# A change to a kernel

A Trainium2 kernel in Tile. Each change is traced through the code before it is run; then its result is given, and at the end why.

## The inputs

From the reference program:

~~~python
D_MODEL = 2048
BATCH = 1
SEQ = 256
DEPTH = 1
N_MIXERS = 3
N_HEADS = 16
HEAD_DIM = D_MODEL // N_HEADS
D_FF = 4 * D_MODEL
CONV_WIDTH = 31
MOBA_BLOCK = 256
MOBA_TOPK = 3
MOBA_Q_CHUNK = 16
FOX_Q_BLOCK = 128
NORM_EPS = 1e-6
NEG_INF = -1e30
LAYER_MIXERS = tuple(i % N_MIXERS for i in range(DEPTH))
N_CONV = LAYER_MIXERS.count(0)
N_MOBA = LAYER_MIXERS.count(1)
N_FOX = LAYER_MIXERS.count(2)
HEAD_DIM_2 = 128
N_HEADS_A = D_MODEL // 256
N_KV_A = max(1, N_HEADS_A // 4)
N_HEADS_B = D_MODEL // 256
GRID_W = 64
NA_ROWS = 8
NA_COLS = 16
Q_BLOCK = 128
ROPE_THETA = 10000.0
ROPE_AXIS_DIM = HEAD_DIM_2 // 2
D_FF_2 = -(-(8 * D_MODEL) // (3 * 256)) * 256
IN_SPLITS = (
    N_HEADS_A * HEAD_DIM_2,
    N_KV_A * HEAD_DIM_2,
    N_KV_A * HEAD_DIM_2,
    N_HEADS_B * HEAD_DIM_2,
    N_HEADS_B * HEAD_DIM_2,
    N_HEADS_B * HEAD_DIM_2,
    D_MODEL,
    D_MODEL,
)
D_IN = sum(IN_SPLITS)
_drawn_inputs = setup_inputs
def setup_inputs(seed=0):
    out = dict(first_inputs(seed))
    for name, value in second_inputs(seed + 1).items():
        if name != "x":
            out[name + "_2"] = value
    return out
def setup_inputs(seed=0):
    import zlib
    import numpy as np
    out = dict(_drawn_inputs(seed))
    spreads = {}
    factors = {'norm1_g': 4.596,
     'norm2_g': 3.33,
     'conv_b_in': 4.764,
     'conv_ln_g': 4.229,
     'conv_ln_b': 4.739,
     'conv_b_out': 2.927,
     'b_ada_2': 5.749,
     'norm1_w_2': 8.0,
     'q_norm_w_2': 8.0,
     'k_norm_w_2': 8.0,
     'nat_rpb_2': 51.242,
     'norm2_w_2': 6.909,
     'conv_dw_b': 3.667}
    for name, (base, spread) in spreads.items():
        noise = np.random.default_rng([zlib.crc32(name.encode()), seed]).standard_normal(out[name].shape)
        drawn = base * np.exp(spread * noise) if base else spread * noise
        out[name] = jnp.asarray(drawn.astype(out[name].dtype))
    for name, factor in factors.items():
        out[name] = (out[name] * factor).astype(out[name].dtype)
    return out
~~~

## The kernel

This version passes the check below. Parts that the changes do not touch are left out, as marked.

~~~python
import math
from contextlib import ExitStack, contextmanager
import numpy as np
import concourse.bass as bass
import concourse.tile as tile
from concourse import mybir
F32 = mybir.dt.float32
F32R = mybir.dt.float32r
AF = mybir.ActivationFunctionType
ALU = mybir.AluOpType
AX = mybir.AxisListType
P = 128
D = 2048
KB = D // P
S = 256
HD = 128
GRID_W = 64
NA_ROWS = 8
NA_COLS = 16
CONV_W = 31
D_FF = 8192
D_FF2 = 5632
EPS = 1e-6
SCALE = HD ** -0.5
FF_GROUPS = (16, 14, 14)
AHEAD = 1
CONV_PACE = 1.1
LN_STEPS = 6
WOUT_PACE = 1.2
MLP_PACE = 0.64
MERGE_PACE = 1.5
FFN_PACE = 0.18
QKV_PACE = 0.3
EARLY = 6
SLICES = 8
NATIVE = (8, 11, 14)
PE_CONV = (4, 10, 14, 15)
POOL_CONV = (1, 3, 5, 7, 9, 12)
NPROD = 8
NU = 7
PAD = 4
TAPS = 8
POOL_TAPS = 8
LAG = 2
RING = 6
QKV_ORDER = [8, 9, 10, 11, *range(8)] + [b + i for i in range(8) for b in (12, 20, 28)]
_VEC = [
    ("c", 16), ("c_2", 16), ("norm1_g", 16), ("norm2_g", 16), ("mod_b", 96),
    ("conv_b_in", 32), ("conv_dw_b", 16), ("conv_ln_g", 16), ("conv_ln_b", 16),
    ("conv_b_out", 16), ("norm1_w_2", 16), ("norm2_w_2", 16), ("b_ada_2", 96),
    ("final_w_2", 16), ("q_norm_w_2", 1), ("k_norm_w_2", 1), ("conv_dw_w", 16 * CONV_W),
    ("conv_pe_w", 32 * len(PE_CONV)),
]
VOFF = {}
_o = 0
for _n, _w in _VEC:
    VOFF[_n] = _o
    _o += _w
NVEC = _o
C_ID, C_COS, C_SIN, C_ROT, C_FLIP, C_MASK, C_REP, NCONST = 0, 128, 384, 640, 768, 896, 960, 992
class Builder:
    def __init__(self, ctx, tc, a):
        self.tc, self.nc, self.a = tc, tc.nc, a
        pool = lambda n, b, **k: ctx.enter_context(tc.tile_pool(name=n, bufs=b, **k))
        self.big = pool("big", 1)
        self.wp = pool("wp", 4)
        self.sp = pool("sp", 4)
        self.tp = pool("tp", 8)
        self.ps = pool("ps", 5, space=bass.MemoryType.PSUM)
        self.n = 0
# ... lines 71 to 73 left out
        self.between = None
        self.plan, self.ahead = self.weights(), []
    @contextmanager
    def in_order(self):
        block = self.nc.cur_bb.bb.instructions
        n = len(block)
        yield
        last = {}
        for i in block[n:]:
            if i.engine in last:
                self.tc.add_manual_dep(
                    i, last[i.engine],
                    mybir.DependencyInfo(mybir.DependencyClass.NoSync, mybir.DependencyReason.DATA),
                    reason="in_order")
            last[i.engine] = i.name
    def nm(self, s):
        self.n += 1
        return f"{s}_{self.n}"
    def t1(self, w=S):
        return self.tp.tile([P, w], F32, tag="t1", name=self.nm("t1"))
    def t2(self):
        return self.tp.tile([P, 2, S], F32, tag="t2", bufs=2, name=self.nm("t2"))
    def small(self, w=16):
        return self.tp.tile([P, w], F32, tag="sm", bufs=4, name=self.nm("sm"))
    def keep(self, shape, name):
        return self.big.tile(shape, F32, tag=name, name=name)
    def mmps(self):
        return self.ps.tile([P, 2 * S], F32, tag="mm", name=self.nm("mm"))
    def aux(self):
        return self.ps.tile([P, 2 * S], F32, tag="aux", bufs=3, name=self.nm("aux"))
    def vec(self, name, i=0, n=1):
        o = VOFF[name] + i
        return self.vecs[:, o:o + n]
    def split(self, hi, lo, src):
        self.nc.scalar.copy(hi, src)
        self.nc.vector.tensor_tensor(out=lo, in0=src, in1=hi, op=ALU.subtract)
    def weights(self):
        a = self.a
        out = []
        for j in range(EARLY, 16):
            out += [(a["conv_in"][16 + j], 16, j not in NATIVE), (a["conv_in"][j], 16)]
        out += [(a["conv_out"][j], 16) for j in range(16)]
        for g in range(4):
            out += [(a["w1"][g * 16 + j], 16) for j in range(16)]
            out += [(a["w2"][j][:, g * D:(g + 1) * D], 16) for j in range(16)]
        out += [(a["win"][b], 16) for b in QKV_ORDER]
        out += [(a["win"][b], 16) for b in (36, 52)]
        for j in range(16):
            if j < 15:
                out += [(a["win"][b + j + 1], 16) for b in (36, 52)]
            out.append((a["oab"][j], 16))
        out += [(a["wout"][j], 16) for j in range(16)]
        f0 = 0
        for n in FF_GROUPS:
            out += [((a["wg"] if j % 2 == 0 else a["wu"])[f0 + j // 2], 16) for j in range(2 * n)]
            out += [(a["wd"][j][:, f0 * P:(f0 + n) * P], n) for j in range(16)]
            f0 += n
        return out
    def take(self):
        while self.plan and len(self.ahead) <= AHEAD:
            self.ahead.append(self.load_w(*self.plan.pop(0)))
        return self.ahead.pop(0)
    def load_w(self, src, nk=16, parted=True):
        w = self.wp.tile([P, nk, P], F32, tag="wf", name=self.nm("wf"))
        self.nc.sync.dma_start(out=w, in_=src.rearrange("p (k c) -> p k c", c=P))
        if not parted:
            return w
        parts = []
        for k0 in range(0, nk, 8):
            n = min(8, nk - k0)
            wh = self.sp.tile([P, n, P], F32R, tag="wh", name=self.nm("wh"))
            wl = self.sp.tile([P, n, P], F32R, tag="wl", name=self.nm("wl"))
            self.nc.scalar.copy(wh, w[:, k0:k0 + n, :])
            if self.between:
                self.between()
            self.nc.vector.tensor_tensor(out=wl, in0=w[:, k0:k0 + n, :], in1=wh, op=ALU.subtract)
            parts.append((wh, wl))
        return parts
    def mm(self, ps, w, k, x, first, last):
        wh, wl = w[k // 8]
        h, l = wh[:, k % 8, :], wl[:, k % 8, :]
        full = x.rearrange("p a t -> p (a t)")
        def main():
            self.nc.tensor.matmul(ps, lhsT=h, rhs=full, start=first, stop=last, skip_group_check=True)
        def corr():
            self.nc.tensor.matmul(ps[:, :S], lhsT=l, rhs=x[:, 0, :], start=False, stop=False, skip_group_check=True)
        if last:
            corr()
            main()
        else:
            main()
            corr()
    def mm_one(self, w, x, nk):
        ps = self.mmps()
        for k in range(nk):
            wh, wl = w[k // 8]
            h, l = wh[:, k % 8, :], wl[:, k % 8, :]
            for i, (a, b) in enumerate(((h, 0), (h, 1), (l, 0))):
                self.nc.tensor.matmul(ps[:, :S], lhsT=a, rhs=x[:, k, b], start=(k == 0 and i == 0),
                                      stop=(k == nk - 1 and i == 2))
        return ps
    def mm_group(self, ws, x, ks, xs=None):
        xs = xs or ks
        pss = [self.mmps() for _ in ws]
        for i, (k, kx) in enumerate(zip(ks, xs)):
            for ps, w in zip(pss, ws):
                self.mm(ps, w, k, x[:, kx], i == 0, i == len(ks) - 1)
        return pss
    def linear(self, n, x, nk, evict, step=None, lead=3):
        j = 0
        while j < n:
            g = lead if j == 0 else 1
            g = min(g, n - j)
            ws = [self.take() for i in range(g)]
            pss = self.mm_group(ws, x, list(range(nk)))
            for i in range(g):
                evict(j + i, pss[i])
                if step:
                    step()
            j += g
    def total(self, ps, bias=None, out=None):
        nc = self.nc
        tb = self.t1()
        s = self.t1() if out is None else out
        if bias is None:
            nc.scalar.copy(tb, ps[:, S:])
        else:
            nc.scalar.activation(tb, ps[:, S:], AF.Identity, bias=bias)
        nc.vector.tensor_tensor(out=s, in0=ps[:, :S], in1=tb, op=ALU.add)
        return s
    def mod_part(self, src, part, cvec, bias, out):
        nc = self.nc
        H = D // 2
        red = self.small()
        for half in range(2):
            acc = self.wp.tile([P, H], F32, tag="acc", bufs=1, name=self.nm("acc"))
            c0 = part * D + half * H
            for k in range(0, KB, 2):
                w = self.wp.tile([P, 2, H], F32, tag="wf", name=self.nm("wm"))
                nc.sync.dma_start(out=w, in_=src[k * P:(k + 2) * P, c0:c0 + H].rearrange("(k p) c -> p k c", p=P))
                for i in range(2):
                    if k + i == 0:
                        nc.vector.tensor_scalar_mul(acc, w[:, 0], cvec[:, 0:1])
                    else:
                        nc.vector.scalar_tensor_tensor(out=acc, in0=w[:, i], scalar=cvec[:, k + i:k + i + 1], in1=acc,
                                                       op0=ALU.mult, op1=ALU.add)
                yield
            for g in range(2):
                tr = self.aux()
                for j in range(4):
                    nc.tensor.transpose(tr[:, j * P:(j + 1) * P], acc[:, (4 * g + j) * P:(4 * g + j + 1) * P],
                                        self.ident)
                nc.vector.tensor_reduce(out=red[:, 8 * half + 4 * g:8 * half + 4 * g + 4],
                                        in_=tr.rearrange("p (j k) -> p j k", k=P), op=ALU.add, axis=AX.X)
        nc.vector.tensor_add(out=out, in0=red, in1=bias)
        yield
    def mod_part_pe(self, src, part, cpad, bias, out):
        nc = self.nc
        row = self.aux()
        for k in range(KB):
            w = self.wp.tile([P, D], F32, tag="wf", name=self.nm("wm"))
            nc.sync.dma_start(out=w, in_=src[k * P:(k + 1) * P, part * D:(part + 1) * D])
            for j in range(4):
                nc.tensor.matmul(row[32 * j:32 * j + 32, :], lhsT=cpad[:, k], rhs=w[:, j * 512:(j + 1) * 512],
                                 start=(k == 0), stop=(k == KB - 1), skip_group_check=True)
            yield
        rows = self.t2().rearrange("p a t -> p (a t)")
        nc.scalar.copy(rows, row)
        tr = self.aux()
        for b in range(4):
            nc.tensor.transpose(tr[:, b * P:(b + 1) * P], rows[:, b * P:(b + 1) * P], self.ident)
        nc.vector.tensor_tensor(out=out.rearrange("p (j b) -> p j b", j=4),
                                in0=tr.rearrange("p (b j c) -> p j b c", b=4, j=4)[:, :, :, 0],
                                in1=bias.rearrange("p (j b) -> p j b", j=4), op=ALU.add)
        yield
    def run(self, gen):
        for _ in gen:
            pass
    def pace(self, rate, wait=0):
        self.rate, self.due = rate, -wait * rate
    def step(self, n=None):
        self.due += self.rate if n is None else n
        while self.due >= 1 and self.jobs:
            self.due -= 1
            while self.jobs:
                try:
                    next(self.jobs[0])
                    break
                except StopIteration:
                    self.jobs.pop(0)
        if not self.jobs:
            self.due = 0.0
    def flush(self):
        while self.jobs:
            self.step(1)
    def advance(self):
        for g in list(self.stages):
            try:
                next(g)
            except StopIteration:
                self.stages.remove(g)
    def rstd(self, ps, out=None):
        nc = self.nc
        v, y, t = self.t1(), self.t1(), self.t1()
        nc.scalar.activation(y, ps, AF.Abs_reciprocal_sqrt, bias=self.eps)
        nc.vector.tensor_scalar_add(v, ps, EPS)
        nc.vector.tensor_tensor(out=t, in0=y, in1=y, op=ALU.mult)
        nc.vector.scalar_tensor_tensor(out=t, in0=t, scalar=-0.5, in1=v, op0=ALU.mult, op1=ALU.mult)
        r = self.t1() if out is None else out
        nc.vector.scalar_tensor_tensor(out=r, in0=t, scalar=1.5, in1=y, op0=ALU.add, op1=ALU.mult)
        return r
    def warm_rsqrt(self, src):
        d = self.small(1)
        self.nc.scalar.activation(d, src, AF.Abs_reciprocal_sqrt, scale=0.0, bias=self.eps)
    def square_sum(self, ps, src, j):
        nc = self.nc
        if j == 0:
            self.sqs = self.tp.tile([P, S], F32, tag="sqs", bufs=1, name=self.nm("sqs"))
            nc.scalar.activation(self.sqs, src, AF.Square)
            return
        sq = self.t1()
        nc.scalar.activation(sq, src, AF.Square)
        if j < KB - 1:
            nc.vector.tensor_tensor(out=self.sqs, in0=self.sqs, in1=sq, op=ALU.add)
        if j == KB - 2:
            nc.tensor.matmul(ps, lhsT=self.ones_d, rhs=self.sqs, start=True, stop=False)
        if j == KB - 1:
            nc.tensor.matmul(ps, lhsT=self.ones_d, rhs=sq, start=False, stop=True)
    def sq_into(self, ps, src, first, last, ones=None):
        sq = self.t1()
        self.nc.scalar.activation(sq, src, AF.Square)
        self.nc.tensor.matmul(ps, lhsT=self.ones_d if ones is None else ones, rhs=sq, start=first, stop=last)
    def norm_to(self, dst, ps, a, b):
        nc = self.nc
        r = self.rstd(ps)
        for kb in range(KB):
            h = self.t1()
            nc.vector.scalar_tensor_tensor(out=h, in0=self.x[:, kb], scalar=a[:, kb:kb + 1], in1=r,
                                           op0=ALU.mult, op1=ALU.mult)
            nc.scalar.activation(dst[:, kb, 0], h, AF.Identity, bias=b[:, kb:kb + 1])
            nc.vector.scalar_tensor_tensor(out=dst[:, kb, 1], in0=h, scalar=b[:, kb:kb + 1], in1=dst[:, kb, 0],
                                           op0=ALU.add, op1=ALU.subtract)
    def gain(self, name, sc, g):
        t = self.keep([P, 16], name)
        self.nc.vector.scalar_tensor_tensor(out=t, in0=sc, scalar=1.0, in1=g, op0=ALU.add, op1=ALU.mult)
        return t
    def actHL(self, tag):
        return self.big.tile([P, KB, 2, S], F32R, tag=tag, name=self.nm(tag))
    def head_norm_rope(self, q, w):
        nc = self.nc
        ps = self.aux()
# ... lines 325 to 335 left out
    def tokens_first(self, v, out):
        nc = self.nc
        tr = self.aux()
        for kb in range(2):
            nc.tensor.transpose(tr[:, kb * P:(kb + 1) * P], v[:, kb * P:(kb + 1) * P], self.ident)
        nc.scalar.copy(out, tr[:, :S])
    def attend(self, q, k, v, dst, bias=None):
# ... lines 343 to 369 left out
        for kb in range(2):
# ... lines 371 to 376 left out
        for kb in range(2):
            nc.tensor.matmul(o[:, :S], lhsT=v[:, kb * P:(kb + 1) * P], rhs=pt[:, kb], start=(kb == 0), stop=(kb == 1))
        self.split(dst[:, 0], dst[:, 1], o[:, :S])
    def build(self):
        nc, a = self.nc, self.a
        pinned = ExitStack()
        pinned.enter_context(self.in_order())
        vecs = self.vecs = self.keep([P, NVEC], "vecs")
        const = self.keep([P, NCONST], "const")
# ... lines 386 to 393 left out
        mask = const[:, C_MASK:C_MASK + GRID_W]
        self.ones_d = self.keep([P, P], "ones_d")
        nc.vector.memset(self.ones_d, 1.0 / D)
        self.eps = self.keep([P, 1], "eps")
        nc.vector.memset(self.eps, EPS)
# ... lines 399 to 411 left out
        def mod_job_pe(i):
            return self.mod_part_pe(a["mod_w"], i - 2, cpad, self.vec("mod_b", i * 16, 16), mod(0, i))
        def mod_job(b, i):
            return self.mod_part(a["mod_w"] if b == 0 else a["w_ada"], i if b else i - 2, sc[:, b * 16:(b + 1) * 16],
                                 self.vec("mod_b" if b == 0 else "b_ada_2", i * 16, 16), mod(b, i))
        SH1, SC1, G1, SH2, SC2, G2 = range(6)
        front = self.big.tile([P, 2 * KB * S], F32, tag="uHL", name="front")
# ... lines 419 to 421 left out
        slots = self.big.tile([P, 4, D], F32, tag="m", name="slots")
        ring = [slots[:, n] for n in range(4)]
        ring += [front[:, KB * S + n * D:KB * S + (n + 1) * D] for n in range(RING - 4)]
        KS = KB // SLICES
        W = KS * P
        def load_mod(n):
            if n < 4 * SLICES:
                nc.sync.dma_start(out=ring[n % RING], in_=a["mod_a"][n // 4, n % 4])
        def load_early(s):
            out = []
            for c0, n in ((0, 8), (8, 4)):
                w = self.wp.tile([P, n * W], F32, tag="wf", name=self.nm("we"))
                nc.sync.dma_start(out=w, in_=a["cin0"][s][:, c0 * W:(c0 + n) * W])
                out += [w[:, q * W:(q + 4) * W] for q in range(0, n, 4)]
            return out
        def mod_slice(s):
            row = self.aux()
            for g in range(4):
                for i in range(4):
                    nc.tensor.matmul(row[32 * i:32 * i + 32, :], lhsT=cpad[:, 4 * g + i],
                                     rhs=ring[(4 * s + g) % RING][:, i * 512:(i + 1) * 512], start=(g == 0),
                                     stop=(g == 3), skip_group_check=True)
                load_mod(4 * s + g + RING)
            rows = self.t2().rearrange("p a t -> p (a t)")
            nc.scalar.copy(rows, row)
            return rows
        def scaled(s):
            for kb in range(s * KS, (s + 1) * KS):
                nc.vector.tensor_tensor(out=xn[:, kb], in0=x[:, kb], in1=r, op=ALU.mult)
        def h_slice(s, rows):
            tr = self.aux()
            for b in range(4):
                nc.tensor.matmul(tr[:, b:b + 1], lhsT=rows[:, b * P:(b + 1) * P], rhs=sel, start=(b == 0),
                                 stop=(b == 3), skip_group_check=True)
            k0 = s * KS
            scl, shf, av = mod(0, SC1)[:, k0:k0 + KS], mod(0, SH1)[:, k0:k0 + KS], a1[:, k0:k0 + KS]
            nc.vector.tensor_tensor(out=scl, in0=tr[:, :KS], in1=self.vec("mod_b", SC1 * 16 + k0, KS), op=ALU.add)
            nc.vector.scalar_tensor_tensor(out=av, in0=scl, scalar=1.0, in1=self.vec("norm1_g", k0, KS),
                                           op0=ALU.add, op1=ALU.mult)
            nc.vector.tensor_tensor(out=shf, in0=tr[:, KS:2 * KS], in1=self.vec("mod_b", SH1 * 16 + k0, KS),
                                    op=ALU.add)
            for kb in range(k0, k0 + KS):
                nc.scalar.activation(xn[:, kb], xn[:, kb], AF.Identity, scale=a1[:, kb:kb + 1],
                                     bias=mod(0, SH1)[:, kb:kb + 1])
                self.split(h[:, kb, 0], h[:, kb, 1], xn[:, kb])
        def split_early(w):
            wh = self.sp.tile([P, 4, KS, P], F32R, tag="wh", name=self.nm("wh"))
            wl = self.sp.tile([P, 4, KS, P], F32R, tag="wl", name=self.nm("wl"))
            self.split(wh.rearrange("p c k n -> p (c k n)"), wl.rearrange("p c k n -> p (c k n)"), w)
            return wh, wl
        def early(s, q, part, cs=range(4)):
            wh, wl = part
            for c in cs:
                i, half = divmod(4 * q + c, 2)
                dst = pairs[i][:, half * S:(half + 1) * S]
                for kk in range(KS):
                    k = s * KS + kk
                    for n, (w, b) in enumerate(((wh, 0), (wh, 1), (wl, 0))):
                        nc.tensor.matmul(dst, lhsT=w[:, c, kk], rhs=h[:, k, b],
                                         start=(k == 0 and n == 0 and half == 0),
                                         stop=(k == KB - 1 and n == 2 and half == 1), skip_group_check=True)
        pairs = [self.mmps() for i in range(EARLY - 1)] + [self.aux()]
        for n in range(4):
            load_mod(n)
        we = load_early(0)
        nc.sync.dma_start(out=const[:, :late_c], in_=a["const"][:, :late_c])
        we1 = load_early(1)
        for n in range(4, RING):
            load_mod(n)
        st = self.aux()
        for kb in range(KB):
            self.square_sum(st[:, :S], x[:, kb], kb)
        r = self.rstd(st[:, :S], out=self.tp.tile([P, S], F32, tag="rs", bufs=1, name="rs"))
        scaled(0)
        rows = mod_slice(0)
        parts = [split_early(we[0])]
        h_slice(0, rows)
        parts += [split_early(we[1]), split_early(we[2])]
        scaled(1)
        wait = []
        queues = {"dve": [], "pool": [], "pe": []}
        live = {}
        clock = [0]
        late, summed = [], []
        def into_mean(now):
            for due, i in [t for t in late if t[0] <= now]:
                late.remove((due, i))
                nc.tensor.matmul(mean[:, :S], lhsT=self.ones_d, rhs=co[:, i], start=not summed,
                                 stop=(len(summed) == KB - 1))
                summed.append(i)
        def tap(i, j):
            return self.vec("conv_dw_w", i * CONV_W + j)
        def done(i):
            late.append((clock[0] + LAG, i))
            del live[i % NU]
        def conv_pe(i, u):
            n = PE_CONV.index(i)
            wd, rep = wdiag[:, n % 2], reps[:, n % 2]
            wt = self.vec("conv_pe_w", 32 * n, 32)
            nc.vector.tensor_tensor(out=wd.rearrange("p (g c) -> p g c", c=32),
                                    in0=const[:, C_REP:C_REP + 32].unsqueeze(1).to_broadcast([P, 32, 32]),
                                    in1=wt.unsqueeze(2).to_broadcast([P, 32, 32]), op=ALU.mult)
            yield
            for gg in range(0, 4, 2):
                ps = self.mmps()
                for g in (gg, gg + 1):
                    for j in range(4):
                        nc.tensor.matmul(ps[32 * j:32 * j + 32, (g - gg) * S:(g - gg + 1) * S],
                                         lhsT=self.ident[:, 32 * g:32 * g + 32], rhs=u[:, PAD - j:PAD - j + S],
                                         start=(g == gg), stop=(g == gg + 1), skip_group_check=True)
                nc.scalar.copy(rep[:, gg * S:(gg + 2) * S], ps)
            yield
            acc = self.mmps()
            for q in range(8):
                for g in range(4):
                    w = wd[:, (8 * g + q) * 32:(8 * g + q + 1) * 32]
                    nc.tensor.matmul(acc[32 * g:32 * g + 32, 4 * q:S], lhsT=w,
                                     rhs=rep[:, g * S:(g + 1) * S - 4 * q], start=(q == 0), stop=(q == 7),
                                     skip_group_check=True)
            nc.scalar.activation(co[:, i], acc[:, :S], AF.Identity, bias=self.vec("conv_dw_b", i))
            done(i)
            yield
        def conv_pool(i, u):
            dst = co[:, i]
            nc.scalar.activation(dst, u[:, PAD:], AF.Identity, scale=tap(i, CONV_W - 1),
                                 bias=self.vec("conv_dw_b", i))
            for j in range(CONV_W - 2, -1, -1):
                s = CONV_W - 1 - j
                pr = prods[:, j % NPROD, :S - s]
                nc.scalar.activation(pr, u[:, PAD:PAD + S - s], AF.Identity, scale=tap(i, j))
                nc.gpsimd.tensor_tensor(out=dst[:, s:], in0=dst[:, s:], in1=pr, op=ALU.add)
                if j == 0:
                    done(i)
                yield
        def conv_dve(i, u):
            acc = self.mmps()[:, :S]
            nc.vector.tensor_scalar_mul(acc, u[:, PAD:], tap(i, CONV_W - 1))
            for j in range(CONV_W - 2, -1, -1):
                s = CONV_W - 1 - j
                nc.vector.scalar_tensor_tensor(out=acc[:, s:], in0=u[:, PAD:PAD + S - s], scalar=tap(i, j),
                                               in1=acc[:, s:], op0=ALU.mult, op1=ALU.add)
                if j == 0:
                    nc.scalar.activation(co[:, i], acc, AF.Identity, bias=self.vec("conv_dw_b", i))
                    done(i)
                yield
        def taps(**n):
            for name, count in n.items():
                q = queues[name]
                while q and count:
                    try:
                        next(q[0])
                        count -= 1
                    except StopIteration:
                        q.pop(0)
        def glu(i, a_ps, sg):
            while i % NU in live:
                taps(**{live[i % NU]: 1})
            u = us[:, i % NU]
            nc.vector.scalar_tensor_tensor(out=u[:, PAD:], in0=a_ps, scalar=self.vec("conv_b_in", i), in1=sg,
                                           op0=ALU.add, op1=ALU.mult)
            kind = "pe" if i in PE_CONV else "pool" if i in POOL_CONV else "dve"
            live[i % NU] = kind
            queues[kind].append({"pe": conv_pe, "pool": conv_pool, "dve": conv_dve}[kind](i, u))
        def early_glu(i):
            sg = self.t1()
            nc.scalar.activation(sg, pairs[i][:, :S], AF.Sigmoid, bias=self.vec("conv_b_in", i + 16))
            glu(i, pairs[i][:, S:], sg)
        for s in range(SLICES):
            more = s + 1 < SLICES
            early(s, 0, parts[0])
            if s + 2 < SLICES:
                we2 = load_early(s + 2)
# ... lines 594 to 596 left out
            if more:
                nxt = [split_early(we1[0]), split_early(we1[1])]
                rows = mod_slice(s + 1)
                early(s, 1, parts[1], (0, 1))
                h_slice(s + 1, rows)
                early(s, 1, parts[1], (2, 3))
                early(s, 2, parts[2])
                if s + 2 < SLICES:
                    scaled(s + 2)
                nxt.append(split_early(we1[2]))
                parts, we1 = nxt, we2
            else:
                room = self.big.tile([P, KB * S + NU * (PAD + S) + 8 * S], F32, tag="m", name="room")
                co = room[:, :KB * S].rearrange("p (k t) -> p k t", t=S)
                d0 = KB * S
                us = room[:, d0:d0 + NU * (PAD + S)].rearrange("p (n t) -> p n t", t=PAD + S)
                reps = room[:, d0 + NU * (PAD + S):].rearrange("p (n t) -> p n t", t=4 * S)
                d0 = KB * S
                prods = front[:, d0:d0 + NPROD * S].rearrange("p (n t) -> p n t", t=S)
                wdiag = front[:, d0 + NPROD * S:].rearrange("p (n t) -> p n t", t=4 * S)
                nc.vector.memset(us[:, :, :PAD], 0.0)
                early_glu(0)
                early_glu(1)
                early(s, 1, parts[1])
                early_glu(2)
                early_glu(3)
                early(s, 2, parts[2])
                w = self.take()
                early_glu(4)
                early_glu(5)
        self.jobs = [mod_job_pe(i) for i in (G1, SC2, SH2)]
        self.pace(CONV_PACE)
        mean = self.aux()
        self.between = lambda: taps(dve=2)
        def turn():
            clock[0] += 1
            self.step()
            taps(dve=TAPS - 4, pool=POOL_TAPS, pe=1)
            into_mean(clock[0])
        for i in range(EARLY, KB):
            sg = self.t1()
            if i in NATIVE:
                ps = self.mmps()
                for k in range(KB):
                    nc.tensor.matmul(ps[:, :S], lhsT=w[:, k], rhs=xn[:, k], start=(k == 0), stop=(k == KB - 1))
            else:
                ps = self.mm_one(w, h, KB)
            w = self.take()
            turn()
            nc.scalar.activation(sg, ps[:, :S], AF.Sigmoid, bias=self.vec("conv_b_in", i + 16))
            ps = self.mm_one(w, h, KB)
            if i < KB - 1:
                w = self.take()
            turn()
            glu(i, ps[:, :S], sg)
        self.between = None
        while any(queues.values()):
            clock[0] += 1
            taps(pe=1, dve=6, pool=4)
            into_mean(clock[0])
        into_mean(1 << 20)
        self.warm_rsqrt(sg[:, 0:1])
        while len(self.jobs) > 2:
            self.step(1)
        var = self.aux()
        mn = self.t1()
        nc.scalar.copy(mn, mean[:, :S])
        for kb in range(KB):
            (nc.gpsimd if kb % 8 in (2, 5, 7) else nc.vector).tensor_tensor(
                out=co[:, kb], in0=co[:, kb], in1=mn, op=ALU.subtract)
            self.sq_into(var[:, :S], co[:, kb], kb == 0, kb == KB - 1)
            if kb % 2:
                self.step(LN_STEPS / 8)
        r = self.rstd(var[:, :S])
        pinned.close()
        self.pace(WOUT_PACE)
        s = self.actHL("uHL")
        for kb in range(KB):
            nc.vector.tensor_tensor(out=co[:, kb], in0=co[:, kb], in1=r, op=ALU.mult)
            t = self.t1()
            nc.scalar.activation(t, co[:, kb], AF.Silu, scale=self.vec("conv_ln_g", kb),
                                 bias=self.vec("conv_ln_b", kb))
            self.split(s[:, kb, 0], s[:, kb, 1], t)
        def residual(j, ps, g, stat=None, part=None):
            if stat is not None and j == KB - 1:
                src = x[:, j]
                if part is not None:
                    src = part[:, j]
                    nc.vector.scalar_tensor_tensor(out=src, in0=src, scalar=g[:, j:j + 1], in1=x[:, j],
                                                   op0=ALU.mult, op1=ALU.add)
                t = self.t1()
                nc.vector.scalar_tensor_tensor(out=t, in0=ps[:, S:], scalar=g[:, j:j + 1], in1=src,
                                               op0=ALU.mult, op1=ALU.add)
                nc.vector.scalar_tensor_tensor(out=x[:, j], in0=ps[:, :S], scalar=g[:, j:j + 1], in1=t,
                                               op0=ALU.mult, op1=ALU.add)
                self.square_sum(stat, x[:, j], j)
                return
            t = self.total(ps)
            if part is not None:
                nc.vector.tensor_tensor(out=t, in0=t, in1=part[:, j], op=ALU.add)
            nc.vector.scalar_tensor_tensor(out=x[:, j], in0=t, scalar=g[:, j:j + 1], in1=x[:, j],
                                           op0=ALU.mult, op1=ALU.add)
            if stat is not None:
                self.square_sum(stat, x[:, j], j)
        def partial(j, ps, part, first):
            if first:
                self.total(ps, out=part[:, j])
            else:
                t = self.total(ps)
                nc.vector.tensor_tensor(out=part[:, j], in0=part[:, j], in1=t, op=ALU.add)
        g1 = self.keep([P, 16], "g1")
        nc.vector.tensor_scalar_add(g1, mod(0, G1), 1.0)
        st = self.aux()
        for j in range(16):
            ps = self.mm_one(self.take(), s, KB)
            t = self.t1()
            nc.scalar.activation(t, ps[:, :S], AF.Identity, bias=self.vec("conv_b_out", j))
            nc.vector.scalar_tensor_tensor(out=x[:, j], in0=t, scalar=g1[:, j:j + 1], in1=x[:, j],
                                           op0=ALU.mult, op1=ALU.add)
            self.square_sum(st[:, :S], x[:, j], j)
            self.step()
        self.flush()
        a2 = self.gain("a2", mod(0, SC2), self.vec("norm2_g", 0, 16))
        h = self.actHL("hHL")
        self.norm_to(h, st[:, :S], a2, mod(0, SH2))
        self.flush()
        self.jobs = [mod_job(0, G2)] + [mod_job(1, i) for i in (SC1, SH1, G1)]
        self.pace(MLP_PACE, 4)
        g2 = self.keep([P, 16], "g2")
        st = self.aux()
        ya = self.big.tile([P, KB, S], F32, tag="m", name="ya1")
        for g in range(4):
            u = self.actHL("uHL")
            def ev_up(j, ps, u=u):
                t, r, v = self.total(ps), self.t1(), self.t1()
                nc.scalar.activation(r, t, AF.Relu)
                nc.scalar.activation(v, r, AF.Square)
                self.split(u[:, j, 0], u[:, j, 1], v)
            self.linear(16, h, KB, ev_up, step=self.step,
                        lead=3 if g == 0 else 1)
            if g < 3:
                self.linear(16, u, KB, lambda j, ps, g=g: partial(j, ps, ya, g == 0), step=self.step, lead=1)
            else:
                self.flush()
                nc.vector.tensor_scalar_add(g2, mod(0, G2), 1.0)
                self.linear(16, u, KB, lambda j, ps: residual(j, ps, g2, st[:, :S], ya), lead=1)
        self.flush()
        a3 = self.gain("a3", mod(1, SC1), self.vec("norm1_w_2", 0, 16))
        h = self.actHL("hHL")
        self.norm_to(h, st[:, :S], a3, mod(1, SH1))
        NB = 8 * 6 * GRID_W
        att = self.big.tile([P, NB + 19 * S], F32, tag="m", name="att")
# ... lines 749 to 753 left out
        def build_bias():
            for hh in range(8):
                raw = self.t2().rearrange("p a t -> p (a t)")[:, :6 * GRID_W]
                for rl in range(2):
                    src = bass.AP(tensor=rpb.tensor, offset=(hh * 15 + 5 - rl) * 127, ap=[[1, 64], [127, 6], [1, 64]])
                    nc.sync.dma_start(out=raw[rl * 64:(rl + 1) * 64].rearrange("p (i c) -> p i c", i=6), in_=src)
                yield
                ps = self.aux()
                nc.tensor.matmul(ps[:, :6 * GRID_W], lhsT=self.flip, rhs=raw, start=True, stop=True)
                nc.vector.tensor_tensor(out=bias[:, hh], in0=ps[:, :6 * GRID_W].rearrange("p (i c) -> p i c", i=6),
                                        in1=mask.unsqueeze(1).to_broadcast([P, 6, GRID_W]), op=ALU.add)
        y = self.actHL("uHL")
        self.stages = [build_bias()]
        def value(t, out):
            self.tokens_first(t, out)
            yield
        def gqa(i):
            yield from self.attend(qg[:, i], kv[:, i // 4], kv[:, 2 + i // 4], y[:, i])
        def nat(t, i):
            v = vr[:, i % 3]
            self.tokens_first(t, v)
            bb = bias[:, i].rearrange("p i c -> p (i c)")
            yield from self.attend(qk[:, i % 2, 0], qk[:, i % 2, 1], v, y[:, 8 + i],
                                   bias=(bb[:, 2 * GRID_W:6 * GRID_W], bb[:, :4 * GRID_W]))
        def ev_qkv(j, ps):
            blk = QKV_ORDER[j]
            new = None
            if blk < 10:
                t = qg[:, blk] if blk < 8 else kv[:, blk - 8]
                self.total(ps, out=t)
                new = self.head_norm_rope(t, self.vec("q_norm_w_2" if blk < 8 else "k_norm_w_2"))
            elif blk < 12:
                new = value(self.total(ps), kv[:, blk - 8])
            elif blk < 28:
                n, i = (blk - 12) // 8, (blk - 12) % 8
                self.total(ps, out=qk[:, i % 2, n])
                if n:
                    new = gqa(i)
            else:
                new = nat(self.total(ps), blk - 28)
            self.advance()
            if new is not None:
                self.stages.append(new)
        self.jobs = [mod_job(1, SC2), mod_job(1, SH2)]
        self.pace(QKV_PACE)
        self.linear(len(QKV_ORDER), h, KB, ev_qkv, step=self.step)
        m = self.actHL("m")
        def gates(j):
            out = []
            for b in (36 + j, 52 + j):
                g = self.t1()
                nc.scalar.activation(g, self.total(self.mm_group([self.take()], h, list(range(16)))[0]),
                                     AF.Sigmoid)
                out.append(g)
                self.advance()
            return out
        nxt = gates(0)
        for j in range(16):
            sa, sb = nxt
            if j < 15:
                nxt = gates(j + 1)
            while self.stages:
                self.advance()
            w = self.take()
            oa = self.total(self.mm_group([w], y, list(range(8)))[0])
            nc.vector.tensor_tensor(out=sa, in0=sa, in1=oa, op=ALU.mult)
            ob = self.total(self.mm_group([w], y, list(range(8, 16)))[0])
            nc.vector.tensor_tensor(out=sb, in0=sb, in1=ob, op=ALU.mult)
            nc.vector.tensor_tensor(out=sa, in0=sa, in1=sb, op=ALU.add)
            self.split(m[:, j, 0], m[:, j, 1], sa)
            self.step(MERGE_PACE)
        self.flush()
        self.warm_rsqrt(sb[:, 0:1])
        st = self.aux()
        self.linear(16, m, KB,
                    lambda j, ps: residual(j, ps, mod(1, G1), st[:, :S]), lead=1)
# ... lines 830 to 833 left out
        self.pace(FFN_PACE, 4)
        st = self.aux()
        ya = self.big.tile([P, KB, S], F32, tag="m", name="ya2")
        f0 = 0
        for gi, n in enumerate(FF_GROUPS):
            u = self.actHL("uHL")
            tmp = {}
            def ev_ff(j, ps, u=u, tmp=tmp):
                t = self.total(ps)
                if j % 2 == 0:
                    g = self.t1()
                    nc.scalar.activation(g, t, AF.Silu)
                    tmp[j] = g
                else:
                    g = tmp.pop(j - 1)
                    v = self.t1()
                    nc.vector.tensor_tensor(out=v, in0=t, in1=g, op=ALU.mult)
                    self.split(u[:, j // 2, 0], u[:, j // 2, 1], v)
# ... lines 852 to 858 left out
                def ev_last(j, ps):
                    residual(j, ps, mod(1, G2), st[:, :S], ya)
                    if j < KB - 1:
                        nc.scalar.activation(ya[:, j], x[:, j], AF.Identity, scale=self.vec("final_w_2", j))
# ... lines 863 to 866 left out
        k0 = 0
# ... lines 868 to 876 left out
def _constants():
# ... lines 878 to 894 left out
    c[:, C_REP:C_REP + 32] = np.tile(np.eye(32, dtype=f), (4, 1))
    c[:, C_MASK:C_MASK + GRID_W] = np.where((kc >= cs) & (kc < cs + NA_COLS), 0.0, -1e30)
    return c
def _blocks(w):
    k, n = w.shape
    return np.ascontiguousarray(w.reshape(k // P, P, n // P, P).transpose(2, 1, 0, 3)).reshape(n // P, P, k)
def _slices(w):
    n = D // SLICES
    v = w[:, :2 * D].reshape(4, 4, P, 2, SLICES, n)[:, :, :, ::-1]
    return np.ascontiguousarray(v.transpose(4, 0, 2, 1, 3, 5)).reshape(SLICES, 4, P, 8 * n)
def _early(blocks):
    order = [b + i for i in range(EARLY) for b in (KB, 0)]
    v = blocks[order].reshape(2 * EARLY, P, SLICES, KB // SLICES, P)
    return np.ascontiguousarray(v.transpose(2, 1, 0, 3, 4)).reshape(SLICES, P, -1)
def _packed_taps(w, b):
    v = np.pad(w[::-1, b * P:(b + 1) * P], ((0, 1), (0, 0)))
    return np.ascontiguousarray(v.reshape(8, 4, 4, 32).transpose(1, 3, 2, 0)).reshape(P, 32)
# ... lines 912 to 944 left out
def kernel(**inputs):
# ... lines 946 to 950 left out
    for name, arr in arrays.items():
        a[name] = nc.dram_tensor(f"in_{name}_dram", arr.shape, mybir.dt.from_np(arr.dtype), kind="ExternalInput").ap()
    a["out"] = nc.dram_tensor("out_0_dram", (P, KB * S), F32, kind="ExternalOutput").ap()
# ... lines 954 to 959 left out
~~~

## The check

Each version is built for the chip and then run in the instruction-level simulator with its race detector on. The run must end, and the outputs must be finite and agree with the reference within bounds. A version can fail by a data race, a semaphore race, a deadlock, NaN or inf, wrong values, a read of memory that it has not written, or a refusal by the build. The simulator fills memory that was never written with NaN and refuses most reads of bytes that still belong to an earlier tile. Tile gives a tile its slot at its first write; tiles of one tag take their slots in the order in which the code first writes them, while other ready work may be reordered; a deadlock over slots is found when the kernel is built. The race detector takes semaphore waits and drains, with what follows from them, as order. Queue order serves between TensorE's matmuls and transposes, except in the row-tile case below; on another engine it does not order a compute instruction's write after an earlier compute instruction's read, whatever the distance. It also counts as data races, when nothing orders them, two engines on one PSUM bank and 32-partition quadrant, reads included; two matmuls from different row tiles of one tiling mode into one bank and quadrant; and two Pool instructions in which different Q7 cores both read or both write the same 16 partitions, the cores being counted from each operand's start partition. A wait on an engine's compute instruction covers its earlier compute instructions. Most reads of SBUF or PSUM bytes last written under another tensor's name are refused, padding included.

## Change 1, to the kernel above

~~~diff
--- before.py
+++ after.py
@@ -25,7 +25,8 @@
 FF_GROUPS = (16, 14, 14)
 AHEAD = 1
 CONV_PACE = 1.1
-LN_STEPS = 6
+FILL = 6
+PILOT = 8
 WOUT_PACE = 1.2
 MLP_PACE = 0.64
 MERGE_PACE = 1.5
@@ -34,13 +35,13 @@
 EARLY = 6
 SLICES = 8
 NATIVE = (8, 11, 14)
-PE_CONV = (4, 10, 14, 15)
+PE_CONV = (4, 14, 15)
 POOL_CONV = (1, 3, 5, 7, 9, 12)
 NPROD = 8
 NU = 7
 PAD = 4
-TAPS = 8
-POOL_TAPS = 8
+TAPS = 10
+POOL_TAPS = 9
 LAG = 2
 RING = 6
 QKV_ORDER = [8, 9, 10, 11, *range(8)] + [b + i for i in range(8) for b in (12, 20, 28)]
@@ -112,7 +113,7 @@
         out = []
         for j in range(EARLY, 16):
             out += [(a["conv_in"][16 + j], 16, j not in NATIVE), (a["conv_in"][j], 16)]
-        out += [(a["conv_out"][j], 16) for j in range(16)]
+        out += [(a["conv_out"][j], 16, j >= 3) for j in range(16)]
         for g in range(4):
             out += [(a["w1"][g * 16 + j], 16) for j in range(16)]
             out += [(a["w2"][j][:, g * D:(g + 1) * D], 16) for j in range(16)]
@@ -129,10 +130,12 @@
             out += [(a["wd"][j][:, f0 * P:(f0 + n) * P], n) for j in range(16)]
             f0 += n
         return out
-    def take(self):
-        while self.plan and len(self.ahead) <= AHEAD:
+    def take(self, ahead=AHEAD):
+        self.ask(ahead + 1)
+        return self.ahead.pop(0)
+    def ask(self, n):
+        while self.plan and len(self.ahead) < n:
             self.ahead.append(self.load_w(*self.plan.pop(0)))
-        return self.ahead.pop(0)
     def load_w(self, src, nk=16, parted=True):
         w = self.wp.tile([P, nk, P], F32, tag="wf", name=self.nm("wf"))
         self.nc.sync.dma_start(out=w, in_=src.rearrange("p (k c) -> p k c", c=P))
@@ -502,13 +505,28 @@
         queues = {"dve": [], "pool": [], "pe": []}
         live = {}
         clock = [0]
-        late, summed = [], []
+        late, summed, squares, centred = [], [], [], [0]
         def into_mean(now):
             for due, i in [t for t in late if t[0] <= now]:
                 late.remove((due, i))
                 nc.tensor.matmul(mean[:, :S], lhsT=self.ones_d, rhs=co[:, i], start=not summed,
-                                 stop=(len(summed) == KB - 1))
+                                 stop=(len(summed) == KB - 1), skip_group_check=True)
                 summed.append(i)
+                if len(summed) == PILOT:
+                    nc.scalar.activation(pilot, mean[:, :S], AF.Identity, scale=float(KB) / PILOT)
+                if len(summed) >= PILOT:
+                    for b in summed if len(summed) == PILOT else [i]:
+                        centre(b)
+        def centre(i):
+            nc.vector.tensor_tensor(out=co[:, i], in0=co[:, i], in1=pilot, op=ALU.subtract)
+            sq = self.t1()
+            nc.scalar.activation(sq, co[:, i], AF.Square)
+            squares.append(sq)
+        def into_var():
+            while squares:
+                centred[0] += 1
+                nc.tensor.matmul(var[:, :S], lhsT=self.ones_d, rhs=squares.pop(0), start=False,
+                                 stop=(centred[0] == KB), skip_group_check=True)
         def tap(i, j):
             return self.vec("conv_dw_w", i * CONV_W + j)
         def done(i):
@@ -626,7 +644,9 @@
                 early_glu(5)
         self.jobs = [mod_job_pe(i) for i in (G1, SC2, SH2)]
         self.pace(CONV_PACE)
-        mean = self.aux()
+        both = self.aux()
+        mean, var = both[:, :S], both[:, S:]
+        pilot = self.tp.tile([P, S], F32, tag="rs", bufs=1, name="pilot")
         self.between = lambda: taps(dve=2)
         def turn():
             clock[0] += 1
@@ -648,35 +668,63 @@
             if i < KB - 1:
                 w = self.take()
             turn()
+            if i == KB - 1:
+                first = [self.take(ahead=0)]
             glu(i, ps[:, :S], sg)
         self.between = None
         while any(queues.values()):
             clock[0] += 1
             taps(pe=1, dve=6, pool=4)
+            self.step(1)
             into_mean(clock[0])
+            into_var()
         into_mean(1 << 20)
         self.warm_rsqrt(sg[:, 0:1])
+        into_var()
+        dm = self.t1()
+        nc.vector.scalar_tensor_tensor(out=dm, in0=pilot, scalar=-1.0, in1=mean, op0=ALU.mult, op1=ALU.add)
+        d2 = self.t1()
+        nc.vector.tensor_tensor(out=d2, in0=dm, in1=dm, op=ALU.mult)
+        v = self.t1()
+        nc.vector.tensor_tensor(out=v, in0=var, in1=d2, op=ALU.subtract)
+        self.step(FILL)
         while len(self.jobs) > 2:
             self.step(1)
-        var = self.aux()
-        mn = self.t1()
-        nc.scalar.copy(mn, mean[:, :S])
+        r = self.rstd(v)
         for kb in range(KB):
-            (nc.gpsimd if kb % 8 in (2, 5, 7) else nc.vector).tensor_tensor(
-                out=co[:, kb], in0=co[:, kb], in1=mn, op=ALU.subtract)
-            self.sq_into(var[:, :S], co[:, kb], kb == 0, kb == KB - 1)
-            if kb % 2:
-                self.step(LN_STEPS / 8)
-        r = self.rstd(var[:, :S])
-        pinned.close()
+            (nc.gpsimd if kb >= 10 else nc.vector).tensor_tensor(out=co[:, kb], in0=co[:, kb], in1=dm,
+                                                                 op=ALU.subtract)
         self.pace(WOUT_PACE)
         s = self.actHL("uHL")
+        def half(w, k0):
+            wh = self.sp.tile([P, 8, P], F32R, tag="wh", name=self.nm("wh"))
+            wl = self.sp.tile([P, 8, P], F32R, tag="wl", name=self.nm("wl"))
+            self.split(wh, wl, w[:, k0:k0 + 8, :])
+            return wh, wl
+        ws = first + [self.take(), self.take(ahead=0)]
+        parts = [half(ws[0], 0), half(ws[1], 0), half(ws[2], 0), half(ws[0], 8)]
+        pss = [self.mmps() for i in range(3)]
+        def product(i, part, k):
+            h, l = part[0][:, k % 8, :], part[1][:, k % 8, :]
+            for n, (w, b) in enumerate(((h, 0), (h, 1), (l, 0))):
+                nc.tensor.matmul(pss[i][:, :S], lhsT=w, rhs=s[:, k, b], start=(k == 0 and n == 0),
+                                 stop=(k == KB - 1 and n == 2))
         for kb in range(KB):
             nc.vector.tensor_tensor(out=co[:, kb], in0=co[:, kb], in1=r, op=ALU.mult)
             t = self.t1()
             nc.scalar.activation(t, co[:, kb], AF.Silu, scale=self.vec("conv_ln_g", kb),
                                  bias=self.vec("conv_ln_b", kb))
             self.split(s[:, kb, 0], s[:, kb, 1], t)
+            if kb < 8:
+                for i in range(3):
+                    product(i, parts[i], kb)
+            else:
+                product(0, parts[3], kb)
+                if kb == 9:
+                    parts += [half(ws[1], 8), half(ws[2], 8)]
+                for k in {9: (), 10: (8, 9), 11: (10, 11)}.get(kb, (kb,) if kb > 11 else ()):
+                    for i in (1, 2):
+                        product(i, parts[3 + i], k)
         def residual(j, ps, g, stat=None, part=None):
             if stat is not None and j == KB - 1:
                 src = x[:, j]
@@ -708,13 +756,17 @@
         nc.vector.tensor_scalar_add(g1, mod(0, G1), 1.0)
         st = self.aux()
         for j in range(16):
-            ps = self.mm_one(self.take(), s, KB)
+            ps = pss[j] if j < 3 else self.mm_one(self.take(), s, KB)
             t = self.t1()
             nc.scalar.activation(t, ps[:, :S], AF.Identity, bias=self.vec("conv_b_out", j))
             nc.vector.scalar_tensor_tensor(out=x[:, j], in0=t, scalar=g1[:, j:j + 1], in1=x[:, j],
                                            op0=ALU.mult, op1=ALU.add)
             self.square_sum(st[:, :S], x[:, j], j)
             self.step()
+            if j == 0:
+                self.ask(1)
+            if j == 2:
+                pinned.close()
         self.flush()
         a2 = self.gain("a2", mod(0, SC2), self.vec("norm2_g", 0, 16))
         h = self.actHL("hHL")
~~~

### Trace

1. The diff, hunk by hunk.
   - Constants: `LN_STEPS` goes; `FILL = 6` and `PILOT = 8` arrive. `PE_CONV` loses 10, so tile 10 moves to the DVE convolution. `TAPS` becomes 10 and `POOL_TAPS` 9.
   - `weights`: `conv_out` 0 to 2 load raw (`j >= 3`), which touches tags "wf", "wh", "wl".
   - `take`/`ask`: adjustable look-ahead.
   - `into_mean`, `centre`, `into_var`: a pilot mean (tag "rs"), squares in tag "t1", a sum in `var`.
   - `both`: one aux bank, `mean` in columns 0..255 and `var` in 256..511.
   - Last main trip: `first = [self.take(ahead=0)]`.
   - Drain loop: `self.step(1)` and `into_var()`; then `dm`, `d2`, `v`, `rstd(v)`, and a recentring split between Pool and DVE.
   - Three output products are interleaved with the Silu loop (4 "wh"/"wl" slots, 3 "mm" banks).
   - Output loop: `pss[j]` for j < 3, `ask(1)` at j = 0, `pinned.close()` at j = 2.

2. Removing 10 from `PE_CONV`. `_VEC` sizes `conv_pe_w` as `32 * len(PE_CONV)` and `conv_pe` indexes by `PE_CONV.index(i)`, so 96 columns serve 3 tiles. The host packing is left out and nothing is assumed of it. Tile 10 is in neither tuple, so `glu` picks "dve". Totals: PE 3, Pool 6, DVE 7 (0, 2, 6, 8, 10, 11, 13), which is 16.

3. `take`/`ask`. The old loop ran while `len <= 1`, the new one while `len < 2`: equal. The plan opens with 20 entries for i = 6..15. The take before the main loop plus 19 inside it make 20. The twentieth loads entry 20, raw `conv_out[0]`. `take(ahead=0)` then asks for 1, finds it and pops it. Later `take()` loads `conv_out[1]` and `[2]`, and `take(ahead=0)` pops the second. Closed.

4. Does `var` begin correctly with every `start=False`? The first mean matmul has `start=not summed`, True. The Trainium skill's PSUM page states that this clears the bits of the whole 2 KiB bank on the written quadrants. All 128 partitions are written, so `var` columns are clear and its first matmul overwrites. Only the first mean matmul has start, so no later clear occurs. Cross-engine accesses to the bank lie in one tensor, which Tile serializes. Closed.

5. `pilot` in tag "rs", bufs=1. The earlier holder is the first `r`, last read by `scaled(7)`, before the main loop. The pilot is written later, on the eighth sum. Its later readers precede the end of the variance arithmetic. Closed.

6. When does the eighth sum happen, and where are its squares consumed? The main loop makes 20 turns, two per i. `turn` is otherwise unchanged: clock, step, `taps(dve=TAPS - 4, pool=POOL_TAPS, pe=1)`, `into_mean(clock[0])`. There is no `into_var()` in it; the calls stand only in the drain loop and after it.
   - Per turn: DVE 6, plus 4 from `between` when the preceding take loads parted weights (two halves, two taps each). Entries 4, 10, 16 and 20 are raw, loaded before turns 3, 9, 15 and 19; turn 20 has no take. Those five turns give 6, the others 10.
   - Each DVE or Pool convolution takes 30 yields, each PE one 3.

7. DVE running count after turns 1 to 20: 10, 20, 26, 36, 46, 56, 66, 76, 82, 92, 102, 112, 122, 132, 138, 148, 158, 168, 174, 180. Tile 0 reaches 30 in the `between` before turn 4 (clock 3, due 5). Tile 2 reaches 60 before turn 7 (clock 6, due 8). Tile 6 reaches 90 in turn 10 (due 12). Tile 8 reaches 120 in turn 13 (due 15). Tile 10 reaches 150 before turn 17 (clock 16, due 18).
   Pool at 9 per turn: tile 1 in turn 4 (due 6), tile 3 in turn 7 (due 9), tile 5 in turn 10 (due 12), tile 7 in turn 14 (due 16), tile 9 in turn 17 (due 19).
   PE: tile 4 in turn 3 (due 5).
   `glu`'s forced taps: tile 7 needs tile 0 done at turn 4, 8 needs 1 at turn 6, 9 needs 2 at turn 8, 10 needs 3 at turn 10, 12 needs 5 at turn 14, 13 needs 6 at turn 16. All are finished, so no forcing shifts these counts.

8. The sums: turn 5 gives tiles 0 and 4 (2), turn 6 tile 1 (3), turn 8 tile 2 (4), turn 9 tile 3 (5), turn 12 tiles 6 and 5 (7), turn 15 tile 8 (8). So `len(summed) == PILOT` is met in turn 15, i = 13, well inside the main loop. There `centre(b)` runs eight times, and each `sq = self.t1()` is written by ScalarE and appended to `squares`. The only reader of a `sq` is `lhsT=self.ones_d, rhs=squares.pop(0)` in `into_var`, after turn 20.

9. Tag "t1" has the pool's `bufs`: `self.tp = pool("tp", 8)`. The eight squares fill all eight slots; `sg` of i = 12 was last read by its `glu` at the end of turn 14. The next t1 write is `nc.scalar.activation(sg, ps[:, :S], AF.Sigmoid, ...)` of i = 13, just after turn 15. It is a ninth tile and needs a square released, which needs an `into_var` matmul on TensorE.

10. Can that matmul be moved ahead of the blocked Sigmoid? `pinned` holds `in_order` open until j == 2, so each engine's instructions are chained in code order by `add_manual_dep`. Before the first var matmul, TensorE must run the mean matmul of tile 10 (turn 18), which reads `co[:, 10]`. ScalarE writes that tile before turn 17, in code after the Sigmoid of i = 13, and ScalarE keeps that order. The chain is: Sigmoid(13) waits for a t1 slot; the slot waits for the var matmul; the var matmul is behind mean(10) on TensorE; mean(10) waits for ScalarE's copy of tile 10; that is behind Sigmoid(13). The cycle is closed and depends on no timing. Turn 16 adds a ninth square as well, which only worsens it.

11. Would it survive a slip of a turn or two in the count? If the eighth sum fell in turn 16 or 17, the Sigmoids of i = 14 and 15 would still need slots while the squares sit unread. The finding has margin.

12. Remaining places. In the drain loop `into_var` follows `into_mean` each trip, and `sq` matmuls there wait on nothing later on ScalarE, so a full t1 rotation is possible. The halves: parts 0 to 2 end at kb = 7, and the two new halves come at kb = 9, so four slots suffice. For k = 8..11 of products 1 and 2, the map gives 8, 9 at kb 10 and 10, 11 at kb 11, then one each, so every k is covered once. Three `pss` banks fit five. The variance, mean of (x − pilot)² minus (mean − pilot)², is the right identity. Pool reads only `co` and `dm`, both SBUF.

13. Weighing: the one fault found is certain on every schedule. Squares produced from turn 15 on hold all eight "t1" slots, while their readers come after the main loop in pinned order. The forecast is a deadlock over slots, found when the kernel is built.

Verdict before the run: it deadlocks (chance of passing: 4 in 100).

### Result

The version deadlocked.

~~~text
DeadlockException: Deadlock detected!
Tile wf_272_2874 (needed by I-2875, InstDMACopy from kernel.py::141) is waiting for a slot of tag 'wf' of pool 'wp' (bufs=4); all of that tag's slots are held by wf_242_2598, wf_253_2706, wf_263_2775, wm_270_2793.
Tile t1_240_2548 (needed by I-2656, InstActivation from kernel.py::666) is waiting for a slot of tag 't1' of pool 'tp' (bufs=8); all of that tag's slots are held by t1_244_2633, t1_245_2636, t1_246_2639, t1_247_2642, t1_248_2645, t1_249_2648, t1_250_2651, t1_251_2654.
If the tiles on a line above must be live at the same time, raise bufs= for their tag or give some of them another tag.
  line 1006, in kernel: with tile.TileContext(nc) as tc, ExitStack() as ctx:
~~~

## Trying a fix

Steps 8 to 10 found it: `t1_240_2548` is the tile that the Sigmoid of i = 13 writes, and `t1_244_2633` to `t1_251_2654` are the eight unread squares. `turn` must issue their `into_var` matmuls right after `into_mean`, before that Sigmoid; the blocked `wf` load follows from it.

~~~diff
--- before.py
+++ after.py
@@ -654,4 +654,5 @@
             taps(dve=TAPS - 4, pool=POOL_TAPS, pe=1)
             into_mean(clock[0])
+            into_var()
         for i in range(EARLY, KB):
             sg = self.t1()
~~~

The eight squares of turn 15 need eight free slots, which they have, and their matmuls now stand ahead of the Sigmoid of i = 13 in every queue. Later turns add few squares beside one live `sg`. The first var matmul still follows the mean matmul that clears the bank. What remains is the unrun tail: three raw `wf` tiles, four `wh` slots and the longer pinned stretch, all of which count out. Chance of passing: 83 in 100.

The patched version passed the check.

The run confirms that consuming the squares in `turn` ends the deadlock, the `wf` wait included, and that the tail, unchanged, passes; the patched version was not run on a chip. It cures the fault. It gives up the slack between squares and `into_var`: the next matmuls stand behind them on TensorE. The matmuls are ahead of the Sigmoid in code order, not "in every queue": they are on TensorE's only. Eight squares still fill the tag, but that alone closes no cycle: a ninth square in the burst would wait for the first square's matmul, and nothing ahead of that matmul on TensorE waits for the ninth square. A larger `PILOT` was not run.

## Why change 1 failed

The rule that decides the case comes from the setup and the code: a tile takes its slot at its first write, and `in_order` keeps each engine's instructions in code order. When all of a tag's slots are held and the releasing reader of each stands behind the next writer of the tag, through any chain of engines, no slot ever comes free. Before the change `sq_into` issued each square's matmul directly after the square, so no burst could build up.

On a chip. The build stops while the instructions are being ordered, so no program exists and nothing reaches a chip.

The trace in hindsight. Steps 6 to 10 decided it, and they hold: the counts put the eighth sum in turn 15, with the squares' reader behind the blocked Sigmoid. Step 2 left the host packing of `conv_pe_w` open; the patched version keeps that change and passes, so the doubt is settled for the simulator. Step 12's clean findings on the variance identity, the interleaved products, the slots of their halves and the `t1` rotation in the drain loop are supported by the same pass, since the patch leaves those lines alone.

To carry over. When a change makes tiles in a burst and moves their reader to a later loop, count the burst against the tag's `bufs` and check whether pinned engine order puts the releasing reader behind the next writer of that tag.
